# A change to a kernel

A Trainium2 kernel in Tile. Each change is traced through the code before it is run; then its result is given, and at the end why.

## The inputs

From the reference program:

~~~python
D_MODEL = 1024
BATCH = 1
SEQ = 256
DEPTH = 1
HEAD_DIM = 64
SB_HEADS = 8
SB_WIDTH = SB_HEADS * HEAD_DIM
RWKV_HEADS = 8
RWKV_WIDTH = RWKV_HEADS * HEAD_DIM
DECAY_RANK = 64
ICLR_RANK = 64
GATE_RANK = 128
RWKV_COLS = 3 * RWKV_WIDTH + DECAY_RANK + ICLR_RANK + GATE_RANK
IN_COLS = 3 * SB_WIDTH + RWKV_COLS + 2 * D_MODEL
PLE_DIM = 256
N_EXPERTS = 32
TOP_K = 4
EXPERT_HIDDEN = D_MODEL
SWIGLU_LIMIT = 7.0
SWIGLU_ALPHA = 1.702
Q_BLOCK = 128
MOE_BLOCK = 256
RMS_EPS = 1e-5
GN_EPS = 64e-5
kernel_name = "hybrid_stickbreak_rwkv7_moe_block"
_drawn_inputs = setup_inputs
def setup_inputs(seed: int = 0) -> dict:
    key = jax.random.key(seed)
    ks = jax.random.split(key, 32)
    L, D, E, F = DEPTH, D_MODEL, N_EXPERTS, EXPERT_HIDDEN
    nrm = lambda k, shape, s: jax.random.normal(k, shape, jnp.float32) * s
    return {
        "x": nrm(ks[0], (BATCH, SEQ, D), 1.0),
        "p": nrm(ks[1], (L, BATCH, SEQ, PLE_DIM), 1.0),
        "mix_norm_g": 1.0 + nrm(ks[2], (L, D), 0.02),
        "w_in": nrm(ks[3], (L, D, IN_COLS), D ** -0.5),
        "rwkv_mu": jax.random.uniform(ks[4], (L, RWKV_COLS), jnp.float32),
        "rwkv_w0": jax.random.uniform(ks[5], (L, RWKV_WIDTH), jnp.float32, -4.0, 1.0),
        "rwkv_w_up": nrm(ks[6], (L, DECAY_RANK, RWKV_WIDTH), 0.5 * DECAY_RANK ** -0.5),
        "rwkv_a0": nrm(ks[7], (L, RWKV_WIDTH), 0.1),
        "rwkv_a_up": nrm(ks[8], (L, ICLR_RANK, RWKV_WIDTH), ICLR_RANK ** -0.5),
        "rwkv_g_up": nrm(ks[9], (L, GATE_RANK, RWKV_WIDTH), GATE_RANK ** -0.5),
        "rwkv_k_k": 0.85 + nrm(ks[10], (L, RWKV_WIDTH), 0.05),
        "rwkv_k_a": 1.0 + nrm(ks[11], (L, RWKV_WIDTH), 0.05),
        "rwkv_r_k": nrm(ks[12], (L, RWKV_HEADS, HEAD_DIM), 0.1),
        "rwkv_lnx_w": 1.0 + nrm(ks[13], (L, RWKV_WIDTH), 0.02),
        "rwkv_lnx_b": nrm(ks[14], (L, RWKV_WIDTH), 0.01),
        "w_out_a": nrm(ks[15], (L, SB_WIDTH, D), SB_WIDTH ** -0.5),
        "w_out_b": nrm(ks[16], (L, RWKV_WIDTH, D), RWKV_WIDTH ** -0.5),
        "w_out": nrm(ks[17], (L, D, D), D ** -0.5),
        "ffn_norm_g": 1.0 + nrm(ks[18], (L, D), 0.02),
        "router_w": nrm(ks[19], (L, D, E), D ** -0.5),
        "router_b": nrm(ks[20], (L, E), 0.01),
        "exp_w1": nrm(ks[21], (L, E, D, 2 * F), D ** -0.5),
        "exp_b1": nrm(ks[22], (L, E, 2 * F), 0.01),
        "exp_w2": nrm(ks[23], (L, E, F, D), F ** -0.5),
        "exp_b2": nrm(ks[24], (L, E, D), 0.01),
        "ple_norm_g": 1.0 + nrm(ks[25], (L, D), 0.02),
        "ple_gate_w": nrm(ks[26], (L, D, D), D ** -0.5),
        "ple_proj_w": nrm(ks[27], (L, PLE_DIM, D), PLE_DIM ** -0.5),
        "final_norm_g": 1.0 + nrm(ks[28], (D,), 0.02),
    }
def setup_inputs(seed=0):
    import zlib
    import numpy as np
    out = dict(_drawn_inputs(seed))
    spreads = {}
    factors = {'rwkv_lnx_w': 2.733,
     'rwkv_lnx_b': 8.764,
     'exp_b1': 8.0,
     'exp_b2': 8.0,
     'ple_norm_g': 47.72,
     'final_norm_g': 7.513}
    for name, (base, spread) in spreads.items():
        noise = np.random.default_rng([zlib.crc32(name.encode()), seed]).standard_normal(out[name].shape)
        drawn = base * np.exp(spread * noise) if base else spread * noise
        out[name] = __import__('jax').numpy.asarray(drawn.astype(out[name].dtype))
    for name, factor in factors.items():
        out[name] = (out[name] * factor).astype(out[name].dtype)
    return out
~~~

## The kernel

This version passes the check below. Parts that the changes do not touch are left out, as marked.

~~~python
import math
from contextlib import ExitStack
import concourse.bass as bass
import concourse.tile as tile
from concourse import mybir
from concourse.bass import ds
from concourse._compat import with_exitstack
F32 = mybir.dt.float32
F32R = mybir.dt.float32r
I32 = mybir.dt.int32
U32 = mybir.dt.uint32
AF = mybir.ActivationFunctionType
# ... lines 13 to 15 left out
P = 128
D = 1024
KT = 8
S = 256
TB = 2
NE = 32
# ... lines 22 to 26 left out
CDEC = math.exp(-0.5)
NREF = 1
NX = NE
# ... lines 30 to 71 left out
def tile_decoder_block(
# ... lines 73 to 77 left out
    exp_w1, exp_b1, exp_w2, exp_b2, ple_norm_g, ple_gate_w, ple_proj_w,
    final_norm_g, out,
):
    nc = tc.nc
    V, A, G, PE = nc.vector, nc.scalar, nc.gpsimd, nc.tensor
# ... lines 83 to 86 left out
    cst = ctx.enter_context(tc.tile_pool(name="cst", bufs=1))
    stream = ctx.enter_context(tc.tile_pool(name="stream", bufs=2))
    small = ctx.enter_context(tc.tile_pool(name="small", bufs=2))
# ... lines 90 to 92 left out
    def act(dst, src, fn, **kw):
# ... lines 94 to 97 left out
        elif fn in (AF.Sigmoid, AF.Tanh):
            tables[0] = None
        A.activation(dst, src, fn, **kw)
    def mm(o, l, r, start, stop):
        PE.matmul(o, l, r, start=start, stop=stop)
    pro = ExitStack()
    gpool = pro.enter_context(tc.tile_pool(name="gpool", bufs=1, side="right"))
    apB_cm = ExitStack()
    apB = apB_cm.enter_context(tc.tile_pool(name="apB", bufs=1, side="right"))
# ... lines 107 to 124 stand in the diff
        if tag in SLAB:
            t = slab_half(tag, shape, dtype)
        else:
            t = (pool or ap_).tile(shape, dtype, tag=tag, name=name.replace(".", "_"), bufs=bufs)
        h = holder.setdefault(tag, [])
        h.append(name)
        tiles[name] = (t, h, bufs)
        return t
    def T(name):
        t, h, bufs = tiles[name]
        assert name in h[-bufs:], "stale " + name
        return t
    x_sb = new("x_sb", "AR", [P, TB, D], pool=slot_p)
# ... lines 138 to 144 left out
           allow_small_or_imprecise_dtypes=True)
    ident = cst.tile([P, P], F32, name="ident")
    V.tensor_scalar(ident, d0, 0.0, None, op0=OP.is_equal)
    nhalf = cst.tile([P, 16], F32, name="nhalf")
    V.memset(nhalf, -0.5)
    w_in_v = w_in.rearrange("(kt q) c -> q kt c", q=P)
# ... lines 151 to 159 stand in the diff
    keys = [u[1:] for u in order if u[0] == "S"]
    seq = [("o", 0, n, 0) for n in range(4)]
    for e in range(NX):
        w1p = [("w1", e, 0, k) for k in range(KT)]
# ... lines 164 to 170 stand in the diff
    keys += seq
    def source(k):
        if isinstance(k, str):
            if k[0] in "ab":
                return (wav if k[0] == "a" else wbv)[:, :, int(k[1]) * 512:(int(k[1]) + 1) * 512]
            return w_in_v[:, :, int(k) * 256:(int(k) + 1) * 256]
        k, e, n, hh = k
        if k == "o":
# ... lines 179 to 190 stand in the diff
    def add_slots(kind, pool, *names):
# ... lines 192 to 201 stand in the diff
                parts[k] = {"st": (st, sl)}
                continue
            src = source(k)
            if len(src.shape) == 4:
                dst = st.rearrange("q (h i c) -> q h i c", h=2, i=2)
                for h in range(2):
                    nc.sync.dma_start(dst[:, h], src[:, h])
            else:
                nc.sync.dma_start(st.rearrange("q (a b) -> q a b", b=src.shape[2]), src)
            parts[k] = {"st": (st, sl), "b": src.shape[2]}
    def high(k):
        assert slots["wh"], "no wh"
        d = parts[k]
        d["wh"] = slot_tile("wh", F32R)
        act(d["wh"][0], d["st"][0], AF.Copy)
    def low(k, eng=None):
        assert slots["wl"], "no wl"
        d = parts[k]
        d["wl"] = slot_tile("wl", F32R)
        (eng or V).tensor_tensor(d["wl"][0], d["st"][0], d["wh"][0].bitcast(F32), op=OP.subtract)
        slots["st"].append(d["st"][1])
        pump()
    def w_part(k, i):
        d = parts[k]
        return d[("wh", "wl")[i]][0].rearrange("q (a b) -> q a b", b=d["b"])
    def w_of(k):
        return w_part(k, 0), w_part(k, 1)
# ... lines 229 to 243 stand in the diff
        return pps.tile([P, 512], F32, tag=tag, name=tag, bufs=bufs)
    def rstd_of(ss, n, scale, eps, tag):
        ms = small.tile([P, n], F32, tag=tag + "m", name=tag + "m")
        V.tensor_scalar(ms, ss, scale, eps, op0=OP.mult, op1=OP.add)
        r = small.tile([P, n], F32, tag=tag + "r", name=tag + "r")
        G.tensor_tensor(r, ms, nhalf[:, 0:n], op=OP.pow)
# ... lines 250 to 252 left out
    def z_T(k, ps):
        for part in range(4):
            w = w_part(k, part // 2)
            for i in range(2) if k == keys[0] and part < 2 else (part % 2,):
                o = ps[:, i * 256:(i + 1) * 256]
                for kt in range(KT):
# ... lines 259 to 261 left out
                    elif k == keys[0]:
# ... lines 263 to 282 left out
    def newb(name, tag):
        return new(name, tag, [P, 512], pool=pps, bufs={"z": 2, "r": 2, "t": 4}[tag])
    def copy(key, dst, src):
        if ENG.get(key, "A") == "A":
# ... lines 287 to 297 left out
    for k_ in keys:
        if isinstance(k_, str):
            units["S" + k_] = ((lambda k=k_: high(k)), [])
            units["D" + k_] = ((lambda k=k_: low(k)), ["S" + k_])
    add_slots("st", stream, "st0", "st1")
    add_slots("wh", stream, "wh0", "wh1")
    add_slots("wl", stream, "wl0", "wl1")
    pump()
# ... lines 306 to 315 left out
    put_rows("kk", rwkv_k_k[0], 4)
# ... lines 317 to 323 left out
    assert NROW == 58
# ... lines 325 to 327 left out
    PE.transpose(psp[:, 0:8], prow0, ident[0:8, 0:8])
# ... lines 329 to 331 left out
    junk = [new(f"junk{tb}", f"e{tb + 1}", [P, D]) for tb in range(TB)]
    ps_n = [newb(f"psn{i}", "t") for i in range(4)]
    def rows_T(tb):
        V.tensor_scalar(junk[tb], x_sb[:, tb, :], rs0[tb], None, op0=OP.mult)
        for kt in range(KT):
            PE.transpose(ps_n[kt // 2][:, (kt % 2) * 256 + tb * P:(kt % 2) * 256 + (tb + 1) * P],
                         junk[tb][:, kt * P:(kt + 1) * P], ident)
    rs0 = []
    for tb in range(TB):
        ss = small.tile([P, 1], F32, tag="nss", name="nss")
        act(junk[tb], x_sb[:, tb, :], AF.Square, accum_out=ss)
        rs0.append(rstd_of(ss, 1, 1.0 / D, RMS_EPS, "n"))
# ... lines 344 to 346 left out
    high(keys[0])
    for k2 in range(4):
        for kt in (2 * k2, 2 * k2 + 1):
            act(hTH[:, kt, :], ps_n[k2][:, (kt % 2) * 256:(kt % 2 + 1) * 256], AF.Copy,
                         scale=pc0[:, kt:kt + 1])
        for kt in (2 * k2, 2 * k2 + 1):
# ... lines 353 to 357 left out
    def _():
        ps = newb("pcT", "r")
        PE.transpose(ps[:, 0:NROW], prow, ident[0:NROW, 0:NROW])
# ... lines 361 to 374 left out
    def chunk(k, tok=False):
# ... lines 376 to 383 left out
        for n in range(4):
            units[f"M{k}.{n}"] = ((lambda n=n: step(n)), ([f"M{k}.{n - 1}"] if n else ["S" + k]) + (["D" + k] if n == 2 else []))
# ... lines 386 to 399 left out
    def _():
# ... lines 401 to 409 left out
    def _():
# ... lines 411 to 417 left out
    def _():
# ... lines 419 to 421 left out
    def _():
        ltm = new("ltm", "qkv0", [P, P], bufs=2)
# ... lines 424 to 427 left out
    def _():
# ... lines 429 to 431 left out
    def _():
        V.tensor_tensor(lvl[:, 1:6, :], lvl[:, 1:6, :], lvl[:, 2:7, :], op=OP.subtract)
    @unit("C6", "C5")
    def _():
        V.tensor_tensor(lvl[:, 1:7, :], lvl[:, 1:7, :], ident.unsqueeze(1).to_broadcast([P, 6, P]), op=OP.add)
    @unit("C7")
    def _():
# ... lines 439 to 441 left out
    def _():
# ... lines 443 to 445 left out
    def _():
        lerp("z12", lo[:, 1, :], 12, 1)
        act(lo[:, 1, :], lo[:, 1, :], AF.Sigmoid)
    def lerp_units(c0, dst, tag, m0, square=False):
        def go(c, i):
            if dst not in tiles:
                e4(dst, tag)
            if square and "kk2" not in tiles:
# ... lines 454 to 456 left out
            if square:
                act(T("kk2")[:, j, :], T(dst)[:, j, :], AF.Square, scale=col("kk", j))
# ... lines 459 to 464 left out
    def lora(which, c):
        key = ("sg", "a", "g")[which]
        if key not in tiles:
            e4(key, ("e4", "e5", "e6")[which])
        dst = T(key)
        ps = newb(f"lora{which}{c}", "r")
        l_ = T("lo")
        for i in range(2):
# ... lines 473 to 477 left out
            elif which == 1:
# ... lines 479 to 482 left out
        ps = T(f"lora{which}{c}")
# ... lines 484 to 497 left out
    def scan(j):
        if "Ls" not in tiles:
# ... lines 500 to 504 left out
    def mid_exp(c):
        if "Lm" not in tiles:
# ... lines 507 to 512 left out
    svx = small.tile([P, 4], F32, tag="svx", name="svx", bufs=1)
    sv = small.tile([P, 4], F32, tag="sv", name="sv", bufs=1)
    @unit("svx", "Lm0 Lm1")
    def _():
# ... lines 517 to 526 left out
    def _():
        act(sv, svx, AF.Exp, scale=-CDEC)
    @unit("kn", "C0 L8.0 L8.1 L9.0 L9.1")
    def _():
        ps = newb("kn", "r")
# ... lines 532 to 536 left out
    def _():
# ... lines 538 to 556 left out
    def _():
# ... lines 558 to 601 left out
        ps = newb(f"gm{tb}{h}p", "t")
# ... lines 603 to 617 left out
        ps = newb(f"vt{tb}", "t")
# ... lines 619 to 623 left out
        ps = newb(f"bk{i}", "t")
# ... lines 625 to 637 left out
        ps = newb(f"bo{c}", "t")
# ... lines 639 to 668 left out
        ps = newb(f"lx{l}{tb}{hf}", "t")
# ... lines 670 to 707 left out
        ps = newb(f"R{tb}", "t")
# ... lines 709 to 719 left out
        ps = newb(f"U{tb}", "t")
# ... lines 721 to 725 left out
        ps = newb(f"F{tb}", "t")
# ... lines 727 to 733 left out
        ps = newb(f"V{tb}", "t")
# ... lines 735 to 738 left out
    def _():
        S1 = new("S1", "lvl", [P, 4, P])
        ps = newb("S1p", "t")
# ... lines 742 to 748 left out
    def sol_y(tb):
        if "YT" not in tiles:
            e4("YT", "e7")
        ps = newb(f"Y{tb}", "t")
# ... lines 753 to 768 left out
    def gn(c):
        if "yc" not in tiles:
            e4("yc", "e4")
            e4("sq", "e11")
        ps = newb(f"gn{c}", "t")
# ... lines 774 to 778 left out
    def _():
        ps = newb("gv", "t")
# ... lines 781 to 788 left out
    def _():
        V.tensor_tensor(T("yc"), T("yc"), T("g"), op=OP.mult)
    @unit("gT", "gv kT")
    def _():
        tiles["gT"] = heads_T(T("vv"), "gTp", "mask2")
    def gb(c):
        heads_bcast(tiles["gT"], newb(f"gb{c}", "t"), c)
    def go(c):
        if not yb:
            for i in range(4):
                yb.append(new(f"yb{i}", f"gm0_{4 + i}", [P, 2, S], F32R, pool=gpool))
# ... lines 800 to 816 left out
    def qkv_out(k):
        t = new(f"q{k}", f"qkv{k // 2}", [P, 2, S], bufs=2)
# ... lines 819 to 826 left out
    def att_bank(name, tag):
        return newb(name, {"r": "t", "t": "r"}[tag] if ENG.get("B" + name) == "G" else tag)
# ... lines 829 to 835 left out
        ps = att_bank(f"qk{h}", "r")
        mm(ps[:, 0:256], kc[rows, ji, 0:P], qc[rows, ji, :], True, True)
        mm(ps[:, 256:384], kc[rows, ji, P:S], qc[rows, ji, P:S], True, True)
    def att_qk_out(h):
        ps = T(f"qk{h}")
        act(T(f"at{h}"), ps[:, 0:384], AF.Abs, scale=0.125)
        V.tensor_scalar(T(f"az{h}"), ps[:, 0:384], 0.125, None, op0=OP.mult)
    def att_sp(h):
        z, t = T(f"az{h}"), T(f"at{h}")
# ... lines 845 to 848 left out
    def att_hl(h):
        tH, tL = (new(f"t{n}{h}", "t" + n, [P, 384], F32R) for n in "HL")
        t = T(f"at{h}")
        act(tH, t, AF.Copy)
        (G if ENG.get(f"al{h}", "V") == "G" else V).tensor_tensor(tL, t, tH.bitcast(F32), op=OP.subtract)
    def att_cum(h):
        tH, tL = T(f"tH{h}"), T(f"tL{h}")
        ps = att_bank(f"cu{h}", "r")
# ... lines 857 to 869 left out
        ps = att_bank(f"av{h}", "r")
# ... lines 871 to 878 left out
        ps = T(f"av{h}")
# ... lines 880 to 888 left out
    def out_mm(w, c2, ps, yH, yL):
        wh, wl = w
        for i in range(2):
            o = ps[:, i * 256:(i + 1) * 256]
            cs = slice((2 * c2 + i) * P, (2 * c2 + i + 1) * P)
            for j in range(4):
                mm(o, wh[:, j, cs], yH(j), j == 0, False)
                mm(o, wh[:, j, cs], yL(j), False, False)
# ... lines 897 to 917 left out
    def merge(c):
        ga, gb = gates["a", c], gates["b", c]
        V.tensor_tensor(flat(gb), flat(gb), T(f"ob{c}"), op=OP.mult)
        (G if ENG.get(f"me{c}", "G") == "G" else V).tensor_tensor(ga, ga, gb, op=OP.add)
# ... lines 922 to 932 left out
    sec = {}
    def more_slots(tag):
        add_slots("st", slot_p, tag)
        pump()
        for t, o in SLAB.items():
            if o == tag:
                holder[t].append(None)
        holder.setdefault(tag, []).append(None)
    for tag, needs in (("p0", "lt610 lt611"), ("p1", "V0 lx610 lx611"), ("p2", "V1"), ("p3", "Y1"), ("AR", "Y1")):
        units["G" + tag] = ((lambda tag=tag: more_slots(tag)), needs.split())
    @unit("X", "oa0 oa1 oa2 oa3 go0 go1 M20.3 M19.3 M18.3 M17.3 M16.3 M15.3 M14.3 M13.3 M5.3 M4.3")
    def _():
        apool_cm.close()
        apB_cm.close()
        ex = sec["ex"] = ctx.enter_context(tc.tile_pool(name="ex", bufs=1, reuse_waits="tile"))
        st2 = ctx.enter_context(tc.tile_pool(name="st2", bufs=1, reuse_waits="tile"))
        add_slots("wh", st2, "wh2")
# ... lines 950 to 956 stand in the diff
        nc.sync.dma_start(rb, router_b[0:1, :].partition_broadcast(P))
        rw = sec["rw"] = ex.tile([P, KT, NE], F32, tag="rw", name="rw")
        nc.sync.dma_start(rw, router_w[0].rearrange("(kt q) e -> q kt e", q=P))
        sec["b1f"] = y1[:, 1, :]
        for i in range(2):
            nc.sync.dma_start(sec["b1f"][64 * i:64 * i + 32, :], exp_b1[0][:, i * D:(i + 1) * D])
        sec["b1c"] = ex.tile([P, 2, 8, NE], F32, name="b1c")
        add_slots("st", st2, "st2", "st3", "st4")
        pump()
        sec["xT"] = ex.tile([P, KT, S], F32, tag="xT", name="xT")
        sec["xg"] = [y0[:, 0, :], y1[:, 0, :]]
        sec["ss4"] = small.tile([P, TB, 4], F32, tag="ss4", name="ss4", bufs=1)
    @unit("C8", "X")
    def _():
        iota64, iota32 = (sec["ex"].tile(sh, F32, name=n) for n, sh in
                          (("iota64", [P, 2, CAP]), ("iota32", [P, NE])))
        sec.update(iota64=iota64, iota32=iota32)
        G.iota(iota64, pattern=[[0, 2], [1, CAP]], base=1, channel_multiplier=0,
               allow_small_or_imprecise_dtypes=True)
        G.iota(iota32, pattern=[[1, NE]], base=0, channel_multiplier=0,
               allow_small_or_imprecise_dtypes=True)
        d1 = sec["ex"].tile([P, P], F32, tag="oh", name="d1")
        G.iota(d1, pattern=[[1, P]], base=0, channel_multiplier=-1, allow_small_or_imprecise_dtypes=True)
        sec["triur"] = sec["ex"].tile([P, P], F32R, tag="triur", name="triur")
        V.tensor_scalar(sec["triur"], d1, 0.0, None, op0=OP.is_gt)
    @unit("rw", "X")
    def _():
        rw = sec["rw"]
        V.tensor_tensor(rw, rw, col("ffn", 0, 8).unsqueeze(2).to_broadcast([P, KT, NE]), op=OP.mult)
    @unit("b1T", "X")
    def _():
        for h in range(2):
# ... lines 989 to 996 stand in the diff
            act(sec["b1c"].rearrange("q g (u h) e -> q h (g u) e", h=2)[:, h],
                T(f"b1p{h}")[:, 0:8 * NE].rearrange("q (u e) -> q u e", e=NE), AF.Copy)
    def wout(c, part):
        if part == 0:
            newb(f"zw{c}", "z")
        ps = T(f"zw{c}")
        w = w_part(seq[c], part)
# ... lines 1004 to 1010 left out
                    mm(o, lL, w[:, kt, :], False, False)
                else:
                    mm(o, lH, w[:, kt, :], False, tb == 1 and kt == KT - 1)
        if part == 1:
            used(seq[c])
            for kind in ("wh", "wl")[:c]:
# ... lines 1017 to 1022 stand in the diff
                        op=OP.add)
    def wout_sq(c):
        cs = slice(c * 256, (c + 1) * 256)
        for tb in range(TB):
            sqj = sec["ex"].tile([P, 256], F32, tag="oh", name="sqj")
            act(sqj, sec["acc"][:, tb, cs], AF.Square, accum_out=sec["ss4"][:, tb, c:c + 1])
    def wout_xg(c):
        cs = slice(c * 256, (c + 1) * 256)
        for tb in range(TB):
            G.tensor_tensor(sec["xg"][tb][:, cs], sec["acc"][:, tb, cs], sec["gB"][:, cs], op=OP.mult)
    def wout_T(c):
        ps = newb(f"xT{c}", "t")
        for i in range(2):
            for tb in range(TB):
                PE.transpose(ps[:, i * 256 + tb * P:i * 256 + (tb + 1) * P],
                             sec["acc"][:, tb, (2 * c + i) * P:(2 * c + i + 1) * P], ident)
    def logits(c):
# ... lines 1040 to 1042 left out
        for kt in (2 * c, 2 * c + 1):
            for tb in range(TB):
                mm(T(f"lg{tb}")[:, 0:NE], sec["xT"][:, kt, tb * P:(tb + 1) * P], sec["rw"][:, kt, :], kt == 0, kt == KT - 1)
    for c in range(4):
# ... lines 1047 to 1052 left out
        units[f"wu{c}"] = ((lambda c=c: copy(f"wu{c}", flat(sec["xT"][:, 2 * c:2 * c + 2, :]), T(f"xT{c}"))), [f"wt{c}"])
        units[f"lg{c}"] = ((lambda c=c: logits(c)), [f"wu{c}", f"lg{c - 1}" if c else "rw"])
    for n in range(4):
        units[f"Q{n}"] = ((lambda n=n: high(seq[n])), [f"Q{n - 1}" if n else "X"])
        units[f"q{n}"] = ((lambda n=n: low(seq[n])), [f"Q{n}"] + ([f"q{n - 1}"] if n else []))
    def emit(order):
        for name in order:
            fn, needs = units[name]
            for n in needs:
                assert n in done, (name, n)
            assert name not in done, name
            fn()
            done.add(name)
        assert len(done) == len(units), set(units) - done
    done.add("S" + keys[0])
    emit(order[1:])
    ex, acc, xg, rb, ss4, b1c, iota64, iota32 = (
        sec[n] for n in ("ex", "acc", "xg", "rb", "ss4", "b1c", "iota64", "iota32"))
    lgp = [T(f"lg{tb}") for tb in range(TB)]
    def warm(ps, n):
        for _ in range(n):
            mm(ps, ident, acc[:, 0, 0:512], True, True)
    ss = small.tile([P, TB], F32, tag="nss", name="ss2")
    V.tensor_reduce(ss, ss4, axis=AX.X, op=OP.add)
    rs = rstd_of(ss, TB, 1.0 / D, RMS_EPS, "n")
    pro.close()
    eb = ctx.enter_context(tc.tile_pool(name="eb", bufs=1, side="right", reuse_waits="tile"))
    add_slots("st", eb, "st10")
    pump()
    hf = eb.tile([P, TB, D], F32, tag="hf", name="hf")
    rt = ex.tile([P, 4, TB, NE], F32, tag="rw", name="rt")
    lg, slot, Wg, wov_g = (rt[:, i] for i in range(4))
    mx = ex.tile([P, TB, 8], F32, name="mx")
    ix = ex.tile([P, TB, 8], U32, name="ix")
    for tb in range(TB):
        V.scalar_tensor_tensor(lg[:, tb, :], lgp[tb][:, 0:NE], rs[:, tb:tb + 1], rb, op0=OP.mult, op1=OP.add)
    for tb in range(TB):
# ... lines 1090 to 1096 stand in the diff
        V.max_index(ix[:, tb, :], mx[:, tb, :], lg[:, tb, :])
    gt = ex.tile([P, TB, TOPK], F32, name="gt")
    V.tensor_tensor(gt, mx[:, :, 0:TOPK], mx[:, :, 0:1].to_broadcast([P, TB, TOPK]), op=OP.subtract)
    act(gt, gt, AF.Exp)
    ixf = ex.tile([P, TB, TOPK], F32, name="ixf")
    V.tensor_copy(ixf, ix[:, :, 0:TOPK])
    oh = ex.tile([P, TB * TOPK, NE], F32, tag="oh", name="oh")
    V.tensor_tensor(oh, iota32.unsqueeze(1).to_broadcast([P, TB * TOPK, NE]),
                    ixf.rearrange("q b k -> q (b k)").unsqueeze(2).to_broadcast([P, TB * TOPK, NE]),
                    op=OP.is_equal)
    mask = ex.tile([P, TB, NE], F32R, name="mask")
# ... lines 1108 to 1110 left out
    mm(rkp[:, 0:NE], sec["triur"], mask[:, 0, :], True, True)
    mm(rkp[:, NE:2 * NE], sec["triur"], mask[:, 1, :], True, False)
    mm(rkp[:, NE:2 * NE], onesr, mask[:, 0, :], False, True)
    rkc = bank("t", 4)
    mm(rkc[:, 0:NE], onesr, mask[:, 0, :], True, False)
    mm(rkc[:, 0:NE], onesr, mask[:, 1, :], False, True)
    V.scalar_tensor_tensor(slot, rkp[:, 0:2 * NE].rearrange("q (b e) -> q b e", e=NE), 1.0, mask.bitcast(F32),
                           op0=OP.add, op1=OP.mult)
    cnt = small.tile([P, 1], F32, tag="cnt", name="cnt")
    V.tensor_reduce(cnt, rkc[:, 0:NE], axis=AX.X, op=OP.max)
    warm(bank("z", 2), WARM[1])
    pps_cm.close()
    xps = ctx.enter_context(tc.tile_pool(name="xps", bufs=1, space=PSUM, reuse_waits="tile"))
    def xbank(tag, bufs=1):
        return xps.tile([P, 512], F32, tag=tag, name=tag, bufs=bufs)
    xp_t, xs_t, pp_t, pt_t, gu_t, gt_t, hp_t, y_t, ps_t, p_t, gte_t, pw_t = ({} for _ in range(12))
    i64 = iota64.rearrange("q a b -> q (a b)")
    def onehots(e):
        p_t[e] = eb.tile([P, TB, P], F32, tag="p2", name="p2", bufs=2)
# ... lines 1130 to 1138 left out
    def gather(e):
        ps = xs_t[e] = xbank("m")
        for tb in range(TB):
            for n, o in enumerate(halves_of(ps)):
                mm(o, p_t[e][:, tb, 0:CAP], hf[:, tb, n * 512:(n + 1) * 512], tb == 0, tb == 1)
    def gather_mid(e):
        xs_t[e, "s"] = eb.tile([P, 512], F32, tag="sg", name="xs")
        act(xs_t[e, "s"], xs_t.pop(e), AF.Copy)
# ... lines 1147 to 1153 stand in the diff
            AF.Copy)
    def scat_T(e):
        ps = pp_t[e] = xbank("m")
        for tb in range(TB):
            PE.transpose(ps[:, tb * P:(tb + 1) * P], pw_t[e][:, tb, :], ident)
    def scat_out(e):
        ps = pp_t.pop(e)[:, 0:S]
        pt_t[e] = eb.tile([P, S], F32R, tag="pt", name="pt", bufs=2)
        V.tensor_scalar(pt_t[e], ps, 0.0, None, op0=OP.is_gt)
        gte_t[e] = small.tile([P, 1], F32, tag="gte", name="gte", bufs=4)
        V.tensor_reduce(gte_t[e], ps, axis=AX.X, op=OP.add)
    def m1(e, k):
        w = parts["w1", e, 0, k]["st"][0]
        for c in range(2):
            if k == 0:
                ps_t["gu", e, c] = xbank(f"gu{c}")
            for h, o in enumerate(halves_of(ps_t["gu", e, c])):
                n = 2 * h + c
                mm(o, xp_t[e][:, k, :], w[:, n * 512:(n + 1) * 512], k == 0, k == KT - 1)
        used(("w1", e, 0, k))
    def m1_out(e):
        gu_t[e] = eb.tile([P, 2, 512], F32, tag="gu", name="gu")
        for c in range(2):
            ps = ps_t.pop(("gu", e, c)).rearrange("q (f two) -> q two f", two=2)
            o = gu_t[e][:, :, c * 256:(c + 1) * 256]
            if c == 0:
                act(o, ps, AF.Copy)
            else:
                V.tensor_copy(o, ps)
# ... lines 1183 to 1192 stand in the diff
        if e < Z:
            us = eb.tile([P, 512], F32, tag="us", name="us")
        else:
            us = flat(eb.tile([P, KT, CAP], F32, tag="xp", name="usz", bufs=2))
        for g, (o, ps) in enumerate(((gs, gp), (us, up))):
            V.tensor_tensor(o.rearrange("q (u s) -> q u s", s=CAP), ps.rearrange("q (u s) -> q u s", s=CAP),
# ... lines 1199 to 1207 left out
    def m2(e, kk):
        if kk == 0:
            ps_t["y", e] = xbank("y")
        h, a = divmod(kk, 2)
        w = parts["w2", e, 0, kk]["st"][0]
        for i in range(2):
            for n, o in enumerate(halves_of(ps_t["y", e])):
                mm(o, hp_t[e][:, 2 * a + i, h, :], w[:, i * D + n * 512:i * D + (n + 1) * 512],
                   kk + i == 0, kk == 3 and i == 1)
        used(("w2", e, 0, kk))
    def m2_out(e, n=None):
        yH, yL = (eb.tile([P, 512], F32R, tag=f"y{t}", name="y" + t) for t in "HL")
        y_t[e, n] = yH, yL
        ps = ps_t.pop(("y", e, n) if n is not None else ("y", e))
        act(yH, ps, AF.Copy, scale=gte_t[e])
        V.scalar_tensor_tensor(yL, ps, gte_t[e], yH.bitcast(F32), op0=OP.mult, op1=OP.subtract)
# ... lines 1224 to 1226 left out
    def scatter(e, tb):
        ps = [xbank(f"sc{n}") for n in range(2)]
        for i in range(2):
            for n in range(2):
                r = slice(64 * n, 64 * n + 64)
                mm(ps[n], pt_t[e][r, tb * P:(tb + 1) * P], y_t[e, None][i][r, :], i == 0, i == 1)
        for n in range(2):
            add_to(tb, n, ps[n])
# ... lines 1235 to 1237 left out
    gather_T(0)
    gather_out(0)
# ... lines 1240 to 1242 left out
    def slot_gates():
# ... lines 1244 to 1246 left out
        V.tensor_tensor(oh, oh, gt.rearrange("q b k -> q (b k)").unsqueeze(2).to_broadcast([P, TB * TOPK, NE]),
# ... lines 1248 to 1250 left out
        V.scalar_tensor_tensor(wov_g, slot, float(CAP), Wg, op0=OP.is_gt, op1=OP.mult)
    b2_t = {}
    def b2_load():
        b2w = ex.tile([NE, D + S], F32, name="b2s")
        b2_t["b2"] = b2w[:, 0:D]
        G.dma_start(b2_t["b2"], exp_b2[0])
        ps = xbank("sc0")
        for tb in range(TB):
            PE.transpose(ps[0:NE, tb * P:(tb + 1) * P], Wg[:, tb, :], ident)
        b2_t["g"] = b2w[:, D:D + S]
        V.tensor_copy(b2_t["g"], ps[0:NE, 0:S])
# ... lines 1262 to 1266 left out
    def overflow():
        with tc.For_i(0, NE, 1) as ei:
            wcol = small.tile([P, TB], F32, tag="wcol", name="wcol", bufs=1)
            V.tensor_copy(wcol, wov_g[:, :, ds(ei, 1)].rearrange("q b o -> q (b o)"))
            with tc.For_i(0, D, P) as hu:
# ... lines 1272 to 1274 left out
                with tc.For_i(0, D, P) as r:
                    st = eb.tile([P, 1, 256], F32, tag="us", name="ow")
                    nc.sync.dma_start(st, exp_w1[0, ds(ei, 1), ds(r, P), ds(hu * 2, 256)].rearrange("o q f -> q o f"))
                    for tb in range(TB):
# ... lines 1279 to 1281 left out
                        PE.transpose(ps[:, 0:P], hx, ident)
                        hxT = eb.tile([P, P], F32, tag="ox", name="hxT")
                        V.tensor_copy(hxT, ps[:, 0:P])
                        mm(ps[:, 256:512], hxT, st[:, 0, :], True, True)
# ... lines 1286 to 1288 left out
                for tb in range(TB):
                    g2 = gu[:, tb, :].rearrange("q (f two) -> q two f", two=2)
                    gs = eb.tile([P, 512], F32, tag="yH", name="ogs")
# ... lines 1292 to 1296 left out
                    PE.transpose(ps[:, tb * P:(tb + 1) * P], gs[:, 0:P], ident)
                V.tensor_copy(hT, ps[:, 0:S])
                for m in range(2):
                    cm = slice(m * 512, (m + 1) * 512)
                    st = eb.tile([P, 1, 512], F32, tag="us", name="ow2")
                    nc.sync.dma_start(st, exp_w2[0, ds(ei, 1), ds(hu, P), cm].rearrange("o q f -> q o f"))
                    for tb in range(TB):
                        ps2 = xbank(f"sc{tb}")
                        mm(ps2, hT[:, tb * P:(tb + 1) * P], st[:, 0, :], True, True)
# ... lines 1306 to 1313 left out
    def ple_T():
        ps = xbank("m")
        for kt in range(2):
            for tb in range(TB):
                PE.transpose(ps[:, kt * 256 + tb * P:kt * 256 + (tb + 1) * P],
                             ple_t["p"][:, tb, kt * P:(kt + 1) * P], ident)
        ple_t["pT"] = eb.tile([P, 2, S], F32, tag="ple_p", name="pT")
        act(flat(ple_t["pT"]), ps, AF.Copy)
    def ple(u):
        n, tb = divmod(u, 2)
        w = parts["pw", 0, 0, 0]["st"][0].rearrange("q (a b) -> q a b", b=D)
        if u == 0:
            ple_t["out"] = parts["po", 0, 0, 0]["st"][0].rearrange("q (a b) -> q a b", b=D)
        ps = xbank(f"sc{u % 2}")
        for kt in range(2):
# ... lines 1329 to 1336 left out
    def rstd2(k, tb):
        r = fin["r" + k, tb] = small.tile([P, 1], F32, tag="r2" + k, name="r2", bufs=2)
        V.tensor_tensor(r, fin[k][:, tb, 0:1], fin[k][:, tb, 1:2], op=OP.add)
        V.tensor_scalar(r, r, 1.0 / D, RMS_EPS, op0=OP.mult, op1=OP.add)
        G.tensor_tensor(r, r, nhalf[:, 0:1], op=OP.pow)
    def x2_T(j, tag):
        ps = fin["T", j] = xbank(tag)
        for i in range(2):
            for tb in range(TB):
                kt = 2 * j + i
                PE.transpose(ps[:, i * 256 + tb * P:i * 256 + (tb + 1) * P], acc[:, tb, kt * P:(kt + 1) * P], ident)
# ... lines 1348 to 1357 left out
    def pg_hi(j):
        wh = fin["w", j, 0] = spare([P, 2, D], F32R)
        act(flat(wh), parts["pg", 0, 0, j]["st"][0], AF.Copy)
    def pg_lo(j):
        wl = fin["w", j, 1] = spare([P, 2, D], F32R)
        d = parts["pg", 0, 0, j]
        V.tensor_tensor(flat(wl), d["st"][0], flat(fin["w", j, 0]).bitcast(F32), op=OP.subtract)
        slots["st"].append(d["st"][1])
    def pg(j, n, tb, which=(0, 1)):
        wh, wl = (fin["w", j, i] if i in which else None for i in range(2))
        if j == 0 and 0 in which:
            fin["pg", n, tb] = xbank((("gu0", "gu1"), ("uT", "y"))[tb][n])
        ps = fin["pg", n, tb]
        H, L = (fin["HL", j // 2][:, i] for i in range(2))
        cs, ts_ = slice(n * 512, (n + 1) * 512), slice(tb * P, (tb + 1) * P)
        for i in range(2):
            k = 2 * (j % 2) + i
            if 0 in which:
                mm(ps, H[:, k, ts_], wh[:, i, cs], j + i == 0, False)
                mm(ps, L[:, k, ts_], wh[:, i, cs], False, False)
# ... lines 1378 to 1388 left out
    def fb_load():
        fin["fB"] = spare([P, D], F32)
# ... lines 1391 to 1396 left out
    Z = NX - 1
    fin["s1"] = small.tile([P, TB, 2], F32, tag="s1", name="s1", bufs=1)
    fin["s2"] = small.tile([P, TB, 2], F32, tag="s2", name="s2", bufs=1)
    b2_at = {B2_AT: b2_load, B2_AT + 1: lambda: b2(0), B2_AT + 2: lambda: b2(1)}
    for e in range(NX):
# ... lines 1402 to 1404 left out
        m1(e, 0)
# ... lines 1406 to 1408 left out
        m1(e, 1)
# ... lines 1410 to 1418 left out
        m1(e, 2)
        scat_T(e)
        scat_out(e)
        if e + 1 < NX:
            weigh(e + 1)
        if e + 2 < NX:
            onehots(e + 2)
# ... lines 1426 to 1445 stand in the diff
                overflow()
        nxt = e + 2 if e else 1
        if nxt < NX:
# ... lines 1449 to 1454 stand in the diff
        m1_out(e)
        if nxt < NX:
            gather_out(nxt)
    def fill(n, tag="m"):
        ps = xbank(tag)
        for _ in range(n):
            mm(ps, ident, hf[:, 0, 0:512], True, True)
    def last(n):
        ps = ps_t["y", Z, n] = xbank(("y", "m")[n])
        for a in range(2):
            w = parts["w2", Z, n, a]["st"][0].rearrange("q (h i c) -> q h i c", h=2, i=2)
            for i in range(2):
                for h, o in enumerate(halves_of(ps)):
                    mm(o, hp_t[Z][:, 2 * a + i, h, :], w[:, h, i, :], a + i == 0, a + i == 2)
            used(("w2", Z, n, a))
    def last_scatter(n):
        for tb in range(TB):
            ps = xbank(f"sc{tb}")
            for i in range(2):
                mm(ps, pt_t[Z][:, tb * P:(tb + 1) * P], y_t[Z, n][i], i == 0, i == 1)
            add_to(tb, n, ps)
    GROUPS = [(n, tb) for tb in range(TB) for n in range(2)]
    m2(Z - 1, 0)
    tr(Z)
    swiglu(Z)
    for kk in range(1, 4):
        m2(Z - 1, kk)
    m2_out(Z - 1)
    for tb in range(TB):
        scatter(Z - 1, tb)
    last(0)
    m2_out(Z, 0)
# ... lines 1487 to 1495 left out
    m2_out(Z, 1)
# ... lines 1497 to 1522 left out
    for k, (n, tb) in enumerate(GROUPS):
# ... lines 1524 to 1537 left out
_INS = ["x", "p", "mix_norm_g", "w_in", "rwkv_mu", "rwkv_w0", "rwkv_w_up", "rwkv_a0", "rwkv_a_up",
        "rwkv_g_up", "rwkv_k_k", "rwkv_k_a", "rwkv_r_k", "rwkv_lnx_w", "rwkv_lnx_b",
        "w_out_a", "w_out_b", "w_out", "ffn_norm_g", "router_w", "router_b",
        "exp_w1", "exp_b1", "exp_w2", "exp_b2", "ple_norm_g", "ple_gate_w", "ple_proj_w",
        "final_norm_g"]
_OUTS = [((1, 256, 1024), "float32")]
def kernel(**inputs):
# ... lines 1545 to 1551 left out
    for name in _INS:
        a = _np.ascontiguousarray(inputs[name])
        arrays[f"in_{name}_dram"] = a
        args.append(nc.dram_tensor(f"in_{name}_dram", a.shape, _mybir.dt.from_np(a.dtype),
                                   kind="ExternalInput").ap())
    for i, (shape, dtype) in enumerate(_OUTS):
        dt = _mybir.dt.from_np(_np.dtype(dtype))
        args.append(nc.dram_tensor(f"out_{i}_dram", shape, dt, kind="ExternalOutput").ap())
# ... lines 1560 to 1563 left out
~~~

## The check

Each version is built for the chip and then run in the instruction-level simulator with its race detector on. The run must end, and the outputs must be finite and agree with the reference within bounds. A version can fail by a data race, a semaphore race, a deadlock, NaN or inf, wrong values, a read of memory that it has not written, or a refusal by the build. The simulator fills memory that was never written with NaN and refuses most reads of bytes that still belong to an earlier tile. Tile gives a tile its slot at its first write; tiles of one tag take their slots in the order in which the code first writes them, while other ready work may be reordered; a deadlock over slots is found when the kernel is built.

## Change 1, to the kernel above

~~~diff
--- before.py
+++ after.py
@@ -107,18 +107,24 @@
     slot_p = ctx.enter_context(tc.tile_pool(name="slot_p", bufs=1))
     apool_cm = ExitStack()
     ap_ = apool_cm.enter_context(tc.tile_pool(name="apool", bufs=1))
-    tiles, holder, banks, slabs = {}, {}, {}, {}
+    tiles, holder, banks = {}, {}, {}
     SLAB = {"e1": "p0", "e3": "p0", "e9": "p1", "e14": "p1", "e13": "p2", "e10": "p2", "e2": "p3", "e5": "p3"}
+    HALF = {t: (big, i) for big, pair in (("st01", ("st0", "st1")), ("wh01", ("wh0", "wh1")), ("wl01", ("wl0", "wl1")),
+                                          ("p01", ("p0", "p1")), ("p23", ("p2", "p3")), ("st23", ("st2", "st3")),
+                                          ("st4w", ("st4", "wh2")), ("y01", ("y0", "y1")))
+            for i, t in enumerate(pair)}
+    bigs = {}
+    def half_of(pool, tag, dtype):
+        big, i = HALF[tag]
+        if bigs.get(big) is None:
+            bigs[big] = pool.tile([P, 4096], F32, tag=big, name=big, bufs=1)
+        v = bigs[big][:, i * 2048:(i + 1) * 2048]
+        return v if dtype == F32 else v.bitcast(dtype)
     def slab_half(tag, shape, dtype):
-        sl, need = SLAB[tag], (F32R if dtype == F32R else F32)
-        if sl not in slabs or slabs[sl].dtype != need:
-            slabs[sl] = slot_p.tile([P, 2048], need, tag=sl, name="slab" + sl)
-            for t, o in SLAB.items():
-                if o == sl:
-                    holder.setdefault(t, []).append(None)
+        sl = SLAB[tag]
         i = [t for t, o in SLAB.items() if o == sl].index(tag) * 1024
-        v = slabs[sl][0:shape[0], i:i + math.prod(shape[1:])]
-        if dtype != need:
+        v = half_of(slot_p, sl, F32)[0:shape[0], i:i + math.prod(shape[1:])]
+        if dtype != F32:
             v = v.bitcast(dtype)
         return v.rearrange("q (a b) -> q a b", b=shape[2]) if len(shape) == 3 else v
     def new(name, tag, shape, dtype=F32, pool=None, bufs=1):
@@ -151,9 +157,9 @@
     wav = w_out_a[0].rearrange("(kt q) c -> q kt c", q=P)
     wbv = w_out_b[0].rearrange("(kt q) c -> q kt c", q=P)
     wov = w_out[0].rearrange("(kt q) c -> q kt c", q=P)
-    w1v = exp_w1[0].rearrange("e (kt q) f -> e q kt f", q=P)
-    w2v = exp_w2[0].rearrange("e (kk q i) c -> e q kk i c", kk=4, i=2)
-    w2z = exp_w2[0, NX - 1].rearrange("(h a q i) c -> q h a i c", h=2, a=2, i=2)
+    w1v = exp_w1[0].rearrange("e (j q i) f -> e q j (i f)", q=P, i=2)
+    w2v = exp_w2[0].rearrange("e (h q i) c -> e q h (i c)", q=P, i=4)
+    w2z = exp_w2[0, NX - 1].rearrange("(h q i) c -> q h i c", q=P, i=4)
     gwv = ple_gate_w[0].rearrange("(kt q) c -> q kt c", q=P)
     pwv = ple_proj_w[0].rearrange("(kt q) c -> q kt c", q=P)
     order = ORDER.split()
@@ -164,7 +170,7 @@
         w2p = [("w2", e - 1, 0, kk) for kk in range(4)] if e else []
         if e == PLE_AT:
             seq += [("pw", 0, 0, 0), ("po", 0, 0, 0)]
-        seq += w1p[:3] + w2p + w1p[3:] if e < NX - 1 else w1p + w2p
+        seq += w1p[:4] + w2p + w1p[4:] if e < NX - 1 else w1p + w2p
     for n in range(2):
         seq += [("w2", NX - 1, n, 0), ("w2", NX - 1, n, 1), ("pg", 0, 0, n)]
     seq += [("pg", 0, 0, 2), ("pg", 0, 0, 3)]
@@ -179,12 +185,10 @@
             return wov[:, :, n * 256:(n + 1) * 256]
         if k == "pw":
             return pwv
-        if k == "w1":
-            return w1v[e][:, hh:hh + 1, :]
-        if k == "w2":
-            if e == NX - 1:
-                return w2z[:, :, hh, :, n * 512:(n + 1) * 512]
-            return w2v[e][:, hh, :, :]
+        if k == "w2" and e == NX - 1:
+            return w2z[:, :, 2 * hh:2 * hh + 2, n * 512:(n + 1) * 512]
+        if k in ("w1", "w2"):
+            return (w1v if k == "w1" else w2v)[e][:, hh // 2, (hh % 2) * 2048:(hh % 2 + 1) * 2048]
         return gwv[:, 2 * hh:2 * hh + 2, :]
     slots = {"st": [], "wh": [], "wl": []}
     parts, nload = {}, [0]
@@ -192,10 +196,55 @@
         slots[kind] += [(pool, n) for n in names]
     def slot_tile(kind, dtype):
         sl = slots[kind].pop(0)
+        if sl[1] in HALF:
+            return half_of(sl[0], sl[1], dtype), sl
         return sl[0].tile([P, 2048], dtype, tag=sl[1], name=sl[1], bufs=1), sl
+    early = [True]
+    big_names = {b for b, _ in HALF.values()}
+    def merge_halves():
+        for big in big_names:
+            two = [sl for sl in slots["st"] if HALF.get(sl[1], ("",))[0] == big]
+            if len(two) == 2:
+                at = max(slots["st"].index(t) for t in two)
+                slots["st"].insert(at + 1, (two[0][0], big))
+                for t in two:
+                    slots["st"].remove(t)
+                bigs[big] = None
+    def to_front(ok):
+        for n, sl in enumerate(slots["st"]):
+            if ok(sl[1]):
+                slots["st"].insert(0, slots["st"].pop(n))
+                return True
+        return False
+    def split_front():
+        pool, big = slots["st"].pop(0)
+        slots["st"][0:0] = [(pool, t) for t, (b, _) in HALF.items() if b == big]
     def pump():
         while slots["st"] and nload[0] < len(keys):
             k = keys[nload[0]]
+            if k[0] in ("w1", "w2") and (k[0] == "w1" or k[1] < NX - 1):
+                merge_halves()
+                first = k[3] % 2 == 0
+                if not to_front(lambda t: (first and t in big_names) or
+                                (t not in big_names and (early[0] or t not in HALF))):
+                    return
+                pool, tag = slots["st"][0]
+                if tag in big_names:
+                    sl = slots["st"].pop(0)
+                    t = pool.tile([P, 4096], F32, tag=tag, name=tag, bufs=1)
+                    nc.sync.dma_start(t, (w1v if k[0] == "w1" else w2v)[k[1]][:, k[3] // 2, :])
+                    left = [2]
+                    for i in range(2):
+                        parts[keys[nload[0]]] = {"st": (t[:, i * 2048:(i + 1) * 2048], sl), "left": left}
+                        nload[0] += 1
+                    continue
+                st, sl = slot_tile("st", F32)
+                nc.sync.dma_start(st, source(k))
+                parts[k] = {"st": (st, sl)}
+                nload[0] += 1
+                continue
+            if not to_front(lambda t: t not in big_names):
+                split_front()
             nload[0] += 1
             st, sl = slot_tile("st", F32)
             if k[0] == "po":
@@ -229,15 +278,27 @@
     def used(k):
         d = parts.pop(k)
         if "wh" not in d:
-            slots["st"].append(d["st"][1])
-            pump()
+            left = d.get("left", [1])
+            left[0] -= 1
+            if not left[0]:
+                slots["st"].append(d["st"][1])
+                pump()
             return
         slots["wh"].append(d["wh"][1])
         slots["wl"].append(d["wl"][1])
     def spare(shape, dtype):
         assert nload[0] == len(keys)
+        if slots["st"][0][1] in big_names:
+            split_front()
         pool, tag = slots["st"].pop(0)
-        return pool.tile(shape, dtype, tag=tag, name="sp_" + tag, bufs=1)
+        if tag not in HALF:
+            return pool.tile(shape, dtype, tag=tag, name="sp_" + tag, bufs=1)
+        v = half_of(pool, tag, dtype)[:, 0:math.prod(shape[1:])]
+        if len(shape) == 3:
+            v = v.rearrange("q (a b) -> q a b", b=shape[2])
+        elif len(shape) == 4:
+            v = v.rearrange("q (a b c) -> q a b c", b=shape[2], c=shape[3])
+        return v
     pps_cm = ExitStack()
     pps = pps_cm.enter_context(tc.tile_pool(name="pps", bufs=2, space=PSUM))
     def bank(tag, bufs):
@@ -950,7 +1011,8 @@
         acc = sec["acc"] = ex.tile([P, TB, D], F32, name="acc")
         for tb in range(TB):
             nc.sync.dma_start(acc[:, tb, :], xv[:, tb, :])
-        y0, y1 = (ex.tile([P, 2, D], F32, tag=f"y{i}", name="xy") for i in range(2))
+        y01 = ex.tile([P, 4, D], F32, tag="y01", name="xy")
+        y0, y1 = y01[:, 0:2], y01[:, 2:4]
         gB = sec["gB"] = y0[:, 1, :]
         nc.sync.dma_start(gB, ffn_norm_g[0:1, :].partition_broadcast(P))
         rb = sec["rb"] = ex.tile([P, NE], F32, name="rb")
@@ -989,8 +1051,8 @@
             ps, r = newb(f"b1p{h}", "t"), slice(64 * h, 64 * h + NE)
             for g in range(2):
                 for u in range(4):
-                    c, o = 512 * (u // 2) + 2 * (u % 2) + g, (g * 4 + u) * NE
-                    PE.transpose(ps[:, o:o + NE], sec["b1f"][r, c:c + 509:4], ident[r, r])
+                    c, o = 2 * u + g, (g * 4 + u) * NE
+                    PE.transpose(ps[:, o:o + NE], sec["b1f"][r, c:c + 1017:8], ident[r, r])
     @unit("b1e", "b1T")
     def _():
         for h in range(2):
@@ -1017,6 +1079,7 @@
                 slots["st"] += slots[kind]
                 slots[kind] = []
             pump()
+            early[0] = c < 3
     def wout_add(c):
         cs = slice(c * 256, (c + 1) * 256)
         V.tensor_tensor(sec["acc"][:, :, cs], sec["acc"][:, :, cs], T(f"zw{c}").rearrange("q (a b) -> q a b", b=256),
@@ -1090,7 +1153,7 @@
         V.max(mx[:, tb, :], lg[:, tb, :])
     for tb in range(TB):
         act(hf[:, tb, :], xg[tb], AF.Copy, scale=rs[:, tb:tb + 1])
-    for tag in ("y0", "y1", "xT"):
+    for tag in ("y01", "xT"):
         add_slots("st", ex, tag)
     pump()
     for tb in range(TB):
@@ -1147,7 +1210,8 @@
     def gather_T(e):
         ps = xs_t[e] = xbank("m")
         for c in range(4):
-            PE.transpose(ps[:, c * P:(c + 1) * P], xs_t[e, "s"][:, c * P:(c + 1) * P], ident)
+            o = 256 * (c // 2) + c % 2
+            PE.transpose(ps[:, c * P:(c + 1) * P], xs_t[e, "s"][:, o:o + 255:2], ident)
     def gather_out(e):
         xp_t[e] = eb.tile([P, KT, CAP], F32, tag="xp", name="xp", bufs=2)
         act(xp_t[e].rearrange("q (n c) s -> q n c s", n=2), xs_t.pop(e).rearrange("q (c n s) -> q n c s", c=4, n=2),
@@ -1183,10 +1247,8 @@
     def tr(e):
         gt_t[e] = (xbank("gT"), xbank("uT"))
         for g in range(2):
-            for a in range(2):
-                for i in range(2):
-                    u = 2 * a + i
-                    PE.transpose(gt_t[e][g][:, u * P:(u + 1) * P], gu_t[e][:, g, 256 * a + i:256 * a + 256:2], ident)
+            for u in range(4):
+                PE.transpose(gt_t[e][g][:, u * P:(u + 1) * P], gu_t[e][:, g, u:u + 509:4], ident)
     def swiglu(e):
         gp, up = gt_t.pop(e)
         gs, sg = (eb.tile([P, 512], F32, tag=n, name=n) for n in ("gs", "sg"))
@@ -1426,20 +1488,18 @@
         if e == 1:
             gather(2)
             gather_mid(2)
+        m1(e, 3)
+        if e == 1:
+            gather_T(2)
+            gather_out(2)
         if e and e < Z:
             for kk in range(4):
                 m2(e - 1, kk)
             m2_out(e - 1)
-        if e == 1:
-            gather_T(2)
-            gather_out(2)
-        m1(e, 3)
         m1(e, 4)
+        m1(e, 5)
         if e and e < Z:
             scatter(e - 1, 0)
-        m1(e, 5)
-        if e and e < Z:
-            scatter(e - 1, 1)
         if e == OVF_AT:
             over = nc.values_load(cnti[0:1, 0:1], min_val=0, max_val=S)
             with tc.If(over > CAP):
@@ -1449,6 +1509,8 @@
             gather(nxt)
             gather_mid(nxt)
         m1(e, 6)
+        if e and e < Z:
+            scatter(e - 1, 1)
         if nxt < NX:
             gather_T(nxt)
         m1(e, 7)
~~~

### Trace

1. The hunks, in order.
 - Slabs: `slabs` goes. `HALF`, `bigs` and `half_of` make pairs of [P, 2048] slots into one [P, 4096] F32 tile per pair; F32R becomes a bitcast.
 - Views: `w1v`, `w2v` and `w2z` get a new row order.
 - Key order: `w1p[:4] + w2p + w1p[4:]`.
 - `source`: 2-D slices for w1/w2.
 - `pump`: merges halves, splits bigs, and loads two parts with one DMA.
 - `used` counts `left`; `spare` splits.
 - `y0`/`y1` become one tile, tag `y01`.
 - `b1T`: step 8. `early[0]` is cleared at c = 3. `add_slots` takes `y01`.
 - `gather_T`: step 2. `tr`: step 4.
 - Main loop: m1(3) moves before m2, scatter(e-1, 0) after m1(5), scatter(e-1, 1) after m1(6).

2. w1 against `xp`. `"e (j q i) f -> e q j (i f)"` puts row 256j+2q+i in part k = 2j+i. `gather_out` writes xp index 4n+c from block c, half n. That needs row 512n + 256(c//2) + 2q + c%2. `gather_T` reads `o = 256 * (c // 2) + c % 2`, step 2. For c = 3 the slice is 257:512:2, which is 128 elements ending at 511. The mapping agrees and stays in bounds.

3. w2 against `hp_t`. `"e (h q i) c -> e q h (i c)"` with i=4 gives hidden row 512h+4q+i. Part kk starts at (kk%2)*2048, so a = kk%2 holds i = 2a and 2a+1. `m2` multiplies `hp_t[e][:, 2 * a + i, h, :]` by `w[:, i*D+...]`, so u must mean hidden 512h+4q+u. `m1_out` stores hidden 512h+256c+f at column 256c+f on partition half h, and `tr` reads `u:u+509:4`, column u+4q. These agree. For u=3 the stop is 512, in range.

4. The bias: b1 column 2·hidden+g within half h is 2(4q+u)+g. The new `c, o = 2 * u + g`, step 8, gives that; the largest stop is 7+1017 = 1024. For the last expert, `w2z[:, :, 2*hh:2*hh+2, ...]` has shape [128,2,2,512]. It goes through the 4-D DMA branch, and `last` reads `w[:, h, i, :]` with `2*a+i`. This matches too.

5. Does the order of parts still hold? Keys for e<31 are w1 0..3, w2(e-1) 0..3, w1 4..7. The loop now consumes m1 0..3, m2 0..3, m1 4..7. At e=31 it is w1 0..7, then w2(30), as consumed after the loop. Consumption of the w1 and w2 parts is in key order.

6. Can `pump` starve on an odd part? After `early` ends, an odd part whose partner took a single needs AR, xT or st10. When that part is needed, all earlier w1 and w2 parts have been used, so its partner's single has been returned and `used` has called `pump()`. A pair loaded whole has both halves in `parts`, and `left` returns the slot at the second use. Nineteen slots existed before (16 halves plus 3 singles), and the same bytes exist now. pw and po hold at most two, preferring non-big slots. No missing key appears.

7. Can a half be overwritten while its big tile still has a user? `merge_halves` needs both halves in `slots["st"]`, and sets `bigs[big] = None`; a half enters that list only after its last reader is traced, as in `low`, `used` and `more_slots`. Until the merge, both halves are views of one live tile, so overlaps are tracked. wh/wl halves enter through `slots["st"] += slots[kind]`, which holds only free ones. After a merge a split finds `None` and makes a new tile. Closed.

8. `y01` is shared by gB, b1f and both xg. The slot is offered after `act(hf[:, tb, :], xg[tb], ...)`; the gB reads in `wout_xg` and the b1f transposes come earlier. Unwritten rows of b1f are not read, since `r = slice(64 * h, 64 * h + NE)`. The space is 2×8 KiB turned into 16 KiB, no growth.

9. F32R as a bitcast of an F32 tile: `act(d["wh"][0], ...)` still writes through an F32R operand, and the matmul reads the same view. The producing instruction keeps its rounding dtype. `low` bitcasts it to F32 for the subtraction. No operand changes its alignment.

10. The big DMA: each partition reads two (w1) or four (w2) adjacent rows, 16 KiB contiguous, over 128 partitions. That is far from the 65,535 descriptors per engine which the Trainium skill gives (DMA: Bandwidth & Descriptors).

11. The loop at e=1: `gather_mid(2)` writes the `sg` tile, then m1(3), then `gather_T(2)` reads it. No printed line there writes another `sg` or `m` tile between them, so that move closes.

12. Moving scatter(e-1, 1): it reads `y_t[e, None][i]`, the tiles of tags `yH` and `yL` made by `m2_out(e-1)` with the pool's `bufs=1`. What now lies between `m2_out(e-1)` and this read? m1(4), m1(5), scatter(e-1, 0), then `if e == OVF_AT:` with `overflow()`, gather(nxt), gather_mid(nxt), m1(6). Does any of these take tag `yH`? `overflow` does: `gs = eb.tile([P, 512], F32, tag="yH", name="ogs")`, in the same pool `eb`, one buffer.

13. Trips by hand, with a middle value e = OVF_AT = 5 as an example. `m2_out(4)` writes `yH` tile A. scatter(4,0) reads A. The If body makes tile B under `yH`; its first write needs A's release. A's release depends on all its accessors, and scatter(4,1) is one of them, now traced after the If. Can scatter(4,1) run ahead? `over` and the If are one discrete unit. Scatter(4,1) also writes `sc0` and `sc1`, and `overflow` allocates `xbank(f"sc{tb}")`, single buffers written in code order, so its own banks come after the overflow's. Thus B waits for scatter(4,1), and scatter(4,1) waits for the overflow's sc tiles, which lie in the If with B. That is a cycle. The If is scheduled whatever the runtime value of `over`, so the count not exceeding CAP does not avoid it.

14. For which OVF_AT does this hold? The guard is `if e and e < Z`, so any value from 1 to 30. At 0 or 31 there is no scatter in that trip. The constant's line is left out. In the old order both scatters preceded `overflow`, so A had no later reader and reuse of `yH` was sound; that protection is what the move removed.

15. The other pieces of the move: in normal trips `yH` is next taken by `m2_out(e)` in trip e+1, after scatter(e-1,1), and no printed line of gather or gather_mid touches `yH`, `yL`, `sc0` or `sc1`. Only the overflow trip breaks.

16. Weighing: the index maps, slot accounting and halves close. The one fault is the `yH` slot claimed by `ogs` while scatter(e-1, 1) still has to read the old tile. It is met at build, on every schedule, provided OVF_AT is between 1 and 30; only 0 or 31 would let the version pass. The forecast is a slot deadlock.

Verdict before the run: it deadlocks (chance of passing: 22 in 100).

### Result

The version deadlocked.

~~~text
DeadlockException: Deadlock detected!
Tile ogs_3630 (needed by I-3568, BassTileConditionalBlock from kernel.py::1505) is waiting for a slot of tag 'yH' of pool 'eb' (bufs=1); all of that tag's slots are held by yH_3534.
If the tiles on a line above must be live at the same time, raise bufs= for their tag or give some of them another tag.
  line 1622, in kernel: with _tile.TileContext(nc) as tc:
~~~

## Trying a fix

Step 13 found this: `ogs_3630`, needed by I-3568, the conditional block, waits for tag `yH` in `eb` (bufs=1), held by `yH_3534`. With these tags at one buffer each, `scatter(e - 1, 1)` must be traced before the If in the overflow trip; elsewhere its new place is sound.

~~~diff
--- before.py
+++ after.py
@@ -1502,4 +1502,6 @@
             scatter(e - 1, 0)
         if e == OVF_AT:
+            if e and e < Z:
+                scatter(e - 1, 1)
             over = nc.values_load(cnti[0:1, 0:1], min_val=0, max_val=S)
             with tc.If(over > CAP):
@@ -1510,5 +1512,5 @@
             gather_mid(nxt)
         m1(e, 6)
-        if e and e < Z:
+        if e and e < Z and e != OVF_AT:
             scatter(e - 1, 1)
         if nxt < NX:
~~~

In trip `OVF_AT` both scatters now precede the If, as before change 1, so the last readers of `yH` and the last users of `sc0` and `sc1` no longer wait on it. Each scatter still runs once per trip and no tile is added. The If keeps its place before `gather(nxt)`. The remaining risk is a fault hidden behind the deadlock, in the merged slots or the F32R bitcasts, since no run has got past it. Chance of passing: 77 in 100.

The patched version was refused by the build.

~~~text
DOES NOT COMPILE: [INTERNAL_ERROR] [NCC_INLA001] Unhandled exception with message: === BIR verification failed ===
Reason: Instruction output is consumed by FP32r matmult I-185 but is not rounded to FP32r
Instruction: I-2803
Opcode: DMACopy
Instruction Source: (DMACopy: I-2803)Source Kernel "kernel:"File "kernel.py",line 242
Output index: 0
Argument AP:
Access Pattern: [[4096,128],[1,2048]]
Offset: 0
Memory Location: {wh01_147}@SB<0,34272>(128x16384)#Internal DebugInfo: <wh01_147||[128, 4096]>
[cut]
~~~

### A second try, on top of the first

The first fault is gone, since the build now gets past slot allocation; one that it hid shows. I-2803, a DMACopy at line 242, writes 2048 elements at offset 0 of `wh01_147`, which FP32r matmul I-185 reads. `half_of` keeps one F32 tile per pair until `merge_halves` clears it. So `wh0`, first filled by `high` as F32R, was then loaded unrounded by DMA within the same tile. Step 9 looked only at `high`. Before change 1 each use made a fresh tile, and slabs changed tile with dtype. A repair must keep rounded and unrounded uses in different tiles. `st4w` mixes them from the start, and the slab pairs likely do, so those go back to single slots. Other pairs get a dtype per tile, and `spare`, with the same slip, obeys it. The cut message shows no further cases.

~~~diff
--- before.py
+++ after.py
@@ -108,9 +108,8 @@
     apool_cm = ExitStack()
     ap_ = apool_cm.enter_context(tc.tile_pool(name="apool", bufs=1))
-    tiles, holder, banks = {}, {}, {}
+    tiles, holder, banks, slabs = {}, {}, {}, {}
     SLAB = {"e1": "p0", "e3": "p0", "e9": "p1", "e14": "p1", "e13": "p2", "e10": "p2", "e2": "p3", "e5": "p3"}
     HALF = {t: (big, i) for big, pair in (("st01", ("st0", "st1")), ("wh01", ("wh0", "wh1")), ("wl01", ("wl0", "wl1")),
-                                          ("p01", ("p0", "p1")), ("p23", ("p2", "p3")), ("st23", ("st2", "st3")),
-                                          ("st4w", ("st4", "wh2")), ("y01", ("y0", "y1")))
+                                          ("st23", ("st2", "st3")), ("y01", ("y0", "y1")))
             for i, t in enumerate(pair)}
     bigs = {}
@@ -118,12 +117,20 @@
         big, i = HALF[tag]
         if bigs.get(big) is None:
-            bigs[big] = pool.tile([P, 4096], F32, tag=big, name=big, bufs=1)
-        v = bigs[big][:, i * 2048:(i + 1) * 2048]
-        return v if dtype == F32 else v.bitcast(dtype)
+            bigs[big] = pool.tile([P, 4096], dtype, tag=big, name=big, bufs=1)
+        assert bigs[big].dtype == dtype, tag
+        return bigs[big][:, i * 2048:(i + 1) * 2048]
+    def fits(tag, dtype):
+        big = bigs.get(HALF[tag][0]) if tag in HALF else None
+        return big is None or big.dtype == dtype
     def slab_half(tag, shape, dtype):
-        sl = SLAB[tag]
+        sl, need = SLAB[tag], (F32R if dtype == F32R else F32)
+        if sl not in slabs or slabs[sl].dtype != need:
+            slabs[sl] = slot_p.tile([P, 2048], need, tag=sl, name="slab" + sl)
+            for t, o in SLAB.items():
+                if o == sl:
+                    holder.setdefault(t, []).append(None)
         i = [t for t, o in SLAB.items() if o == sl].index(tag) * 1024
-        v = half_of(slot_p, sl, F32)[0:shape[0], i:i + math.prod(shape[1:])]
-        if dtype != F32:
+        v = slabs[sl][0:shape[0], i:i + math.prod(shape[1:])]
+        if dtype != need:
             v = v.bitcast(dtype)
         return v.rearrange("q (a b) -> q a b", b=shape[2]) if len(shape) == 3 else v
@@ -227,5 +234,5 @@
                 first = k[3] % 2 == 0
                 if not to_front(lambda t: (first and t in big_names) or
-                                (t not in big_names and (early[0] or t not in HALF))):
+                                (t not in big_names and fits(t, F32) and (early[0] or t not in HALF))):
                     return
                 pool, tag = slots["st"][0]
@@ -244,5 +251,7 @@
                 nload[0] += 1
                 continue
-            if not to_front(lambda t: t not in big_names):
+            if not to_front(lambda t: t not in big_names and fits(t, F32)):
+                if not to_front(lambda t: t in big_names):
+                    return
                 split_front()
             nload[0] += 1
@@ -289,4 +298,6 @@
     def spare(shape, dtype):
         assert nload[0] == len(keys)
+        merge_halves()
+        assert to_front(lambda t: fits(t, dtype)), "no spare"
         if slots["st"][0][1] in big_names:
             split_front()
~~~

Each paired tile now has one dtype, and the dtype changes only after both halves are free and a merge makes a fresh tile. The slabs regain their old protection. Five pairs and nine singles still make nineteen slots. The new risks are a half stranded by its dtype, so that `spare` finds none, a part held back too long in `pump`, and space for changed tile sizes. Uses of `spare` in left-out lines cannot be counted, which weighs most. Chance of passing: 66 in 100.

The patched version passed the check.

The run confirms that both build refusals are gone and that the outputs agree; the patched version was not run on a chip. It cures both faults, and gives up the pairs `p01`, `p23` and `st4w` and the later second scatter in the overflow trip. Dropping the slab pairs rests on left-out lines and was not tested alone. "Step 9 looked only at `high`" is false: it also names `low` and the matmul.

## Why change 1 failed

A tag has `bufs` slots, and a slot is free only when every accessor of its tile is done. This comes from Tile's slot handling. Before the change both scatters were written ahead of `overflow()`, so `yH` had no reader left when the block borrowed the tag. After it, `scatter(e - 1, 1)` was written behind the block and still had to read the `yH` tile, so the block waited for a slot that only this later reader could free.

The second rule comes from the build's own verification, as its message puts it for this DMA load of weights: what an FP32r matmul consumes must be written rounded to FP32r. The tile that it named was fed by a DMA whose bytes, loaded in a later use of the half, the matmul was not meant to read. So reuse of a half in time does not separate the two inside one tile. Before the change `slot_tile` made a tile for each use, and `slab_half` made a new one whenever `slabs[sl].dtype != need`. A bitcast of a shared F32 tile gives no such separation.

On a chip. The build stops while the instructions are being ordered, so no program exists and nothing reaches a chip.

The trace in hindsight. Steps 12 and 13 decided the first fault. Step 13 is wrong in one detail that does not change its outcome: `over = nc.values_load(...)` is written before `with tc.If(over > CAP):`, so only the body of the If is the discrete unit. The `sc` half of its cycle is likely, as the message does not name it.

Step 9 missed the second fault: it followed the F32R writer and reader, and not the F32 loads that later share their tile. So "The one fault" in step 16 is false, and so are its claim that the halves close and its claim that 0 or 31 would let the version pass, since the dtype fault does not depend on `OVF_AT`. Step 14 rested on that left-out constant; the first result shows that it lies from 1 to 30.

The pass of the patched version does not settle the slot accounting of steps 6 and 7 as they stood, because the patch changed the pairs and the choice of slots. The counts of 19 slots and 16 KiB per partition, and the stops 512 and 1024, hold when recounted.

To carry over. When a reader is moved past a conditional block, list every tag the block allocates, including rarely taken overflow code that borrows tags. For each such tag, check that the block can get the slots it needs without a tile whose reader is written after the block and has to wait for it. With one buffer, a single such tile is enough to deadlock. When separate tiles are merged into one, list every writer of the whole tile over its life, and keep rounded F32R uses apart from plain F32 loads.
